# A change to a kernel

A Trainium2 kernel in raw Bass. Each change is traced through the code before it is run; then its result is given, and at the end why.

## The inputs

From the reference program:

~~~python
D_MODEL = 1024
BATCH = 1
SEQ = 128
DEPTH = 4
DEC_BATCH = 1
DEC_SEQ = 256
PAST_LEN = 128
GRID_W = 64
N_MIXERS = 3
N_ATTN_LAYERS = (DEPTH + 2) // 3
N_CONV_LAYERS = (DEPTH + 1) // 3
N_HGRN_LAYERS = DEPTH // 3
N_MOD = 9
N_NORMS = 6
D_FF = 2816
FFN_RES = 0.5
ATTN_HEADS = 16
ATTN_KV_HEADS = 4
ATTN_GROUPS = ATTN_HEADS // ATTN_KV_HEADS
HEAD_DIM = 64
ATTN_DIM = ATTN_HEADS * HEAD_DIM
WINDOW = 128
BLOCK = 128
ATTN_SCALE = HEAD_DIM ** -0.5
ROPE_BASE = 10000.0
ROPE_PAIRS_PER_AXIS = HEAD_DIM // 4
CONV_WIDTH = 3
HGRN_HEADS = 8
HGRN_DK = 128
HGRN_DV = D_MODEL // HGRN_HEADS
HGRN_FD = HGRN_HEADS * HGRN_DK
CHUNK = 16
EPS = 1e-6
kernel_name = 'hybrid_diffusion_prefix_trunk_step'
_drawn_inputs = setup_inputs
def setup_inputs(seed: int = 0) -> dict:
    key = jax.random.key(seed)
    ks = jax.random.split(key, 24)
    nrm = lambda k, shape, s: jax.random.normal(k, shape, jnp.float32) * s
    D = D_MODEL
    qkv_dim = ATTN_DIM + 2 * ATTN_KV_HEADS * HEAD_DIM
    return {
        'x_prompt': nrm(ks[0], (BATCH, SEQ, D), 1.0),
        'x_sample': nrm(ks[1], (DEC_BATCH, DEC_SEQ, D), 1.0),
        'cache_k': nrm(ks[2], (DEC_BATCH, N_ATTN_LAYERS, PAST_LEN, ATTN_KV_HEADS, HEAD_DIM), 1.0),
        'cache_v': nrm(ks[3], (DEC_BATCH, N_ATTN_LAYERS, PAST_LEN, ATTN_KV_HEADS, HEAD_DIM), 1.0),
        'state_hgrn': nrm(ks[4], (DEC_BATCH, N_HGRN_LAYERS, 2, HGRN_HEADS, HGRN_DK, HGRN_DV), 0.5),
        'c': nrm(ks[5], (DEC_BATCH, D), 1.0),
        'c_ctx': nrm(ks[6], (D,), 1.0),
        'w_ada': nrm(ks[7], (DEPTH, D, N_MOD * D), 0.5 * D ** -0.5),
        'b_ada': nrm(ks[8], (DEPTH, N_MOD * D), 0.01),
        'norm_g': 1.0 + nrm(ks[9], (DEPTH, N_NORMS, D), 0.05),
        'w_ffn_in': nrm(ks[10], (DEPTH, 2, D, 2 * D_FF), D ** -0.5),
        'w_ffn_out': nrm(ks[11], (DEPTH, 2, D_FF, D), D_FF ** -0.5),
        'w_attn_qkv': nrm(ks[12], (N_ATTN_LAYERS, D, qkv_dim), D ** -0.5),
        'w_attn_o': nrm(ks[13], (N_ATTN_LAYERS, ATTN_DIM, D), ATTN_DIM ** -0.5),
        'attn_sink': nrm(ks[14], (N_ATTN_LAYERS, ATTN_HEADS), 1.0),
        'w_conv_in': nrm(ks[15], (N_CONV_LAYERS, D, 3 * D), D ** -0.5),
        'conv_w': nrm(ks[16], (N_CONV_LAYERS, CONV_WIDTH, D), CONV_WIDTH ** -0.5),
        'conv_b': nrm(ks[17], (N_CONV_LAYERS, D), 0.01),
        'w_conv_out': nrm(ks[18], (N_CONV_LAYERS, D, D), D ** -0.5),
        'w_hgrn_in': nrm(ks[19], (N_HGRN_LAYERS, D, 3 * HGRN_FD + 2 * D), D ** -0.5),
        'hgrn_lb': nrm(ks[20], (2, DEPTH, HGRN_FD), 1.0),
        'hgrn_norm_g': 1.0 + nrm(ks[21], (N_HGRN_LAYERS, HGRN_DV), 0.05),
        'w_hgrn_out': nrm(ks[22], (N_HGRN_LAYERS, D, D), D ** -0.5),
    }
def setup_inputs(seed=0):
    import zlib
    import numpy as np
    out = dict(_drawn_inputs(seed))
    spreads = {}
    factors = {'state_hgrn': 8.0, 'attn_sink': 8.0, 'conv_b': 22.205, 'hgrn_norm_g': 17.066}
    for name, (base, spread) in spreads.items():
        noise = np.random.default_rng([zlib.crc32(name.encode()), seed]).standard_normal(out[name].shape)
        drawn = base * np.exp(spread * noise) if base else spread * noise
        out[name] = jnp.asarray(drawn.astype(out[name].dtype))
    for name, factor in factors.items():
        out[name] = (out[name] * factor).astype(out[name].dtype)
    return out
~~~

## The kernel

This version passes the check below. Parts that the changes do not touch are left out, as marked.

~~~python
from contextlib import ExitStack
import numpy as np
import concourse.bass as bass
from concourse import mybir
F32 = mybir.dt.float32
F32R = mybir.dt.float32r
I32 = mybir.dt.int32
ALU = mybir.AluOpType
ACT = mybir.ActivationFunctionType
AX_X = mybir.AxisListType.X
P = 128
D = 1024
# ... lines 13 to 15 left out
NT = T // P
# ... lines 17 to 81 left out
def build(nc, ins, outs, n_sub=12):
    W = ins
    sub_kind = ["ffn", "attn", "ffn", "ffn", "conv", "ffn", "ffn", "hgrn", "ffn", "ffn", "attn", "ffn"][:n_sub]
# ... lines 85 to 129 left out
    for s in range(N_SUB):
        mine, srcs = ffn_blocks(s) if sub_kind[s] == "ffn" else mixer_blocks(s)
# ... lines 132 to 146 left out
    def ffn_number(s):
        return sub_kind[:s].count("ffn")
# ... lines 149 to 165 left out
    for s in range(N_SUB):
        for u in range(*units_of[s]):
            if sub_kind[s] != "ffn":
# ... lines 169 to 265 left out
    h_lo_last, y_made, y_var_made, y_r_made, hn_made, hn_turned = (
        sem("h_lo_last"), sem("y_made"), sem("y_var_made"), sem("y_r_made"), sem("hn_made"), sem("hn_turned"))
    hf_low, hf_high = sem("hf_low"), sem("hf_high")
    h_low_made, h_high_made, h_lo_made = sem("h_low_made"), sem("h_high_made"), sem("h_lo_made")
# ... lines 270 to 728 left out
    def gp_attn(gp, s):
        G = nc.gpsimd
        a, mi = attn_number(s), mixer_number(s)
        def cosine(n):
            kind, i = ROPE_ORDER[n]
            gp.wait_ge(rope_rot, ROPE * a + n + 1)
            if kind == "k":
                gp.wait_ge(k_dup_copied, KVH * a + i + 1)
            G.tensor_tensor(rope_dst(n), rope_dst(n), cos_t, ALU.mult).then_inc(rope_cos, 1)
        def low_part(c):
            gp.wait_ge(mix_hi_made, DC * mi + c + 1)
            G.tensor_tensor(o_lo[:, c, :], tmp[:, 2 + c % 2, :], o_hi[:, c, :].bitcast(F32),
                            ALU.subtract).then_inc(o_lo_made, 1)
        gp.wait_ge(attn_in, 16 * 5 * (a + 1))
# ... lines 743 to 788 left out
    def gp_mix(gp, ph, i):
        G = nc.gpsimd
        if ph.kind == "conv_g":
            for j in range(4):
                c = 4 * i + j
                gp.wait_ge(mix_hi_made, DC * mixer_number(ph.s) + c + 1)
                G.tensor_tensor(o_lo[:, c, :], tmp[:, j, :], o_hi[:, c, :].bitcast(F32),
                                ALU.subtract).then_inc(o_lo_made, 1)
    def gp_core(gp, s):
        if sub_kind[s] == "hgrn":
            gp_hgrn_core(gp, s)
        elif sub_kind[s] == "attn":
            gp_attn(gp, s)
# ... lines 802 to 1207 left out
    def gp_hgrn_core(gp, s):
        G = nc.gpsimd
        mi = mixer_number(s)
        gp.wait_ge(mods_made, units_end[s])
        def decays(z, i, lv):
            h = 2 * i + z
            if lv == 0:
                need(gp, q_step[z], Q_STEPS * i)
                gp.wait_ge(scr_done[z], SCORE_STEPS * i + 1)
# ... lines 1217 to 1220 left out
            else:
                gp.wait_ge(t_step[z], T_STEPS * i + 1 + lv)
# ... lines 1223 to 1225 left out
        def level(z, i, lv):
            h = 2 * i + z
            if lv < LOW:
                gp.wait_ge(scr_done[z], SCORE_STEPS * i + 1)
                gp.wait_ge(woven_made[z], LOW * i + lv + 1)
            else:
                gp.wait_ge(scr_done[z], SCORE_STEPS * i + 2 + lv)
            need(gp, k_step[z], K_STEPS * i + 2 * lv)
            if lv > 0:
                gp.wait_ge(t_step[z], T_STEPS * i + 1 + lv)
# ... lines 1236 to 1238 left out
        def norm_root(z, i):
            gp.wait_ge(var_read[z], i + 1)
            G.tensor_tensor(hg_r[z][:, 4:4 + NT], hg_r[z][:, 0:NT], m_half, ALU.pow).then_inc(root_made[z], 1)
        def low_part(z, i):
            h = 2 * i + z
            gp.wait_ge(mix_hi_made, DC * mi + h + 1)
# ... lines 1245 to 1276 left out
    def _(sp):
# ... lines 1278 to 1307 left out
        def sub_layer(s):
            b0 = first_block[s]
            slabs = {}
            if sub_kind[s] == "ffn":
# ... lines 1312 to 1314 left out
            for b in range(n_blocks(s)):
                if s > 0 or b >= 4:
                    load_block(b0 + b)
                for u, k in slabs.get(b, ()):
                    if s > 0 and sub_kind[s - 1] == "attn":
                        sp.wait_ge(pv_done, DC * (attn_number(s - 1) + 1))
                    load_ada(u, k)
                if sub_kind[s] == "attn":
                    for u in range(*units_of[s]):
                        load_unit(s, u, b)
                if sub_kind[s] == "ffn":
                    if b == n_blocks(s) - 3:
                        write_gains(s)
                elif b == (3 if sub_kind[s] == "attn" else 12):
                    sp_core_start(sp, s)
                elif sub_kind[s] == "hgrn" and b % SLOTS == 4 and b > 2 * SLOTS:
                    i = b // SLOTS - 2
                    sp_hgrn_state_out(sp, i)
                    sp_hgrn_state_in(sp, i + 1)
            if sub_kind[s] != "ffn":
                write_gains(s)
            if sub_kind[s] == "attn":
                sp_core(sp, s)
                sp.wait_ge(prob_made, HEADS * (attn_number(s) + 1))
                sp.wait_ge(pt_done, HEADS * attn_number(s) + HEADS - 1)
            if sub_kind[s] == "hgrn":
                for z in range(2):
                    sp.wait_ge(scr_done[z], SCORE_STEPS * (PAIRS - 1) + 1 + LOW)
            read_gains(s)
            if sub_kind[s] == "hgrn":
                sp_core(sp, s)
        def first_slabs(ns):
            for n in ns:
                sp.dma_start(ada_first[n][:, :], ada_src(direct_units[n // DC], n % DC)).then_inc(ada_first_in[n], 16)
        first_slabs(range(3))
        sp.dma_start(base_k[:, :], ins["k_base"]).then_inc(consts_in, 16)
        for r0, nr, src in ((CW, 24, W["conv_w"].rearrange("l j (r p) -> (l j r) p", p=P)),
                            (CB, 8, W["conv_b"].rearrange("l (r p) -> (l r) p", p=P)),
                            (CC, 8, W["c"].rearrange("b (r p) -> (b r) p", p=P)),
                            (CX, 8, W["c_ctx"].rearrange("(r p) -> r p", p=P)),
                            (LB, 64, W["hgrn_lb"].rearrange("d l (r p) -> (d l r) p", p=P)),
                            (NG, 1, W["hgrn_norm_g"])):
            sp.dma_start(vin[r0:r0 + nr, 5, :], src).then_inc(vec_in, 16)
        first_slabs(range(3, 5))
        sp.dma_start(y[:, 0, :], W["x_prompt"][0]).then_inc(x_in, 16)
        sp.dma_start(y[:, 1:3, :], W["x_sample"][0].rearrange("(t p) d -> p t d", p=P)).then_inc(x_in, 16)
        first_slabs(range(5, 2 * DC))
        for b in range(4):
            load_block(b)
        for s in range(N_SUB):
            sub_layer(s)
        def store(dst, t):
            for n in range(2):
                sp.wait_ge(y_made, 2 * NT * (N_SUB - 1) + 2 * t + n + 1)
                sp.dma_start(dst[:, columns(n)], y[:, t, columns(n)]).then_inc(out_stored, 16)
        store(outs["y_prompt"][0], 0)
        for t in (1, 2):
            store(outs["y_sample"][0, (t - 1) * P:t * P, :], t)
        sp.wait_ge(out_stored, 16 * (2 * NT + stores_until(N_SUB)))
    @blk.tensor
    def _(pe):
        mm = nc.tensor.matmul
        def in_block(b, bank):
            pe.wait_ge(w_lo_made, b + 1)
            out = psum[bank][:, 0:T]
            for k in range(DC):
                wh = w_hi[:, b % RING, k * P:(k + 1) * P]
                wl = w_lo[:, b % RING, k * P:(k + 1) * P]
                mm(out, wh, h_hi[:, k, :], start=(k == 0), stop=False)
                mm(out, wh, h_lo[:, k, :], start=False, stop=False)
                last = mm(out, wl, h_hi[:, k, :], start=False, stop=(k == DC - 1))
            last.then_inc(block_done, 1)
        def first_blocks(s, banks):
            b0, n = first_block[s], 2 * NT * (s + 1)
            for pair in range(DC // 2):
                pe.wait_ge(h_low_made if pair < 2 else h_high_made, n - 1 + pair % 2)
                rest = slice(P, T)
                for j, bank in enumerate(banks):
                    if pair == 0:
                        pe.wait_ge(w_lo_made, b0 + j + 1)
                    for k in (2 * pair, 2 * pair + 1):
                        for w in (w_hi, w_lo):
# ... lines 1397 to 1403 stand in the diff
                        last = mm(psum[bank][:, 0:T], w_hi[:, (b0 + j) % RING, k * P:(k + 1) * P], h_lo[:, k, :],
                                  start=False, stop=(k == 3), skip_group_check=True)
                    if half == 0:
                        last.then_inc(block_done, 1)
        def first_tile(s, ks=range(DC)):
            b0 = first_block[s]
            places = [(k, j) for k in ks for j in range(2)]
            if s == 0:
                places = [(k, j) for j in range(2) for k in range(DC)]
            for k, j in places:
                pe.wait_ge(h_low_made if k < 4 else h_high_made, 2 * NT * s + 2)
                pe.wait_ge(w_lo_made, b0 + j + 1)
                for w in (w_hi, w_lo):
                    mm(psum[first_banks(s)[j]][:, 0:P], w[:, (b0 + j) % RING, k * P:(k + 1) * P], h_hi[:, k, 0:P],
                       start=(k == 0 and w is w_hi), stop=False, skip_group_check=True)
        def first_banks(s):
            return (6, 7) if sub_kind[s] == "ffn" else (0, 1)
        def out_half(b, t, n, hi, lo, opens, closes):
            out = psum[2 * t + n][:, :]
            mm(out, hi[:, tokens(t)], w_hi[:, b % RING, columns(n)], start=opens, stop=False)
            mm(out, hi[:, tokens(t)], w_lo[:, b % RING, columns(n)], start=False, stop=False)
            return mm(out, lo[:, tokens(t)], w_hi[:, b % RING, columns(n)], start=False, stop=closes)
        def moving_out(s, c):
            if sub_kind[s] == "ffn":
                return h2_hi[:, c % H2, :], h2_lo[:, c % H2, :]
            return o_hi[:, c, :], o_lo[:, c, :]
        def out_ready(s, c):
            if sub_kind[s] == "ffn":
                pe.wait_ge(h2_lo_made, FC * ffn_number(s) + c + 1)
            else:
                pe.wait_ge(o_lo_made, DC * mixer_number(s) + c + 1 + CREDIT)
        def out_block(s, c, b, tiles=range(NT)):
            pe.wait_ge(w_lo_made, b + 1)
            out_ready(s, c)
            hi, lo = moving_out(s, c)
            for t in tiles:
                for n in range(2):
                    last = out_half(b, t, n, hi, lo, c == 0, False)
            if t == NT - 1:
                last.then_inc(block_done, 1)
        def turn_normed(e, t, parts=range(2)):
            for half in parts:
                pe.wait_ge(hn_made, 2 * (NT * e + t) + half + 1)
                for k in range(4 * half, 4 * half + 4):
                    last = nc.tensor.transpose(psum[2 * t + half][:, k % 4 * P:(k % 4 + 1) * P],
                                               hn[:, t % 2, k * P:(k + 1) * P], ident)
                last.then_inc(hn_turned, 1)
        def out_tail(s, chunks, b):
            e = s + 1
            order = [(n, i) for n in range(2) for i in range(TAIL)]
            late_last = [(n, i) for n in range(2) for i in range(TAIL - 1)] + [(0, TAIL - 1), (1, TAIL - 1)]
            for t in range(NT):
                for n, i in late_last if t == 0 else order:
                    if t == 0 and n == 0:
                        pe.wait_ge(w_lo_made, b + i + 1)
                        out_ready(s, chunks[i])
                    hi, lo = moving_out(s, chunks[i])
                    last = out_half(b + i, t, n, hi, lo, False, i == TAIL - 1)
                    if t == NT - 1 and n == 1:
                        last.then_inc(block_done, 1)
                    elif i == TAIL - 1:
                        last.then_inc(acc_done, 1)
                    if t == NT - 1 and n == 0 and i == 0 and e < N_SUB:
                        turn_normed(e, 0, (0,) if sub_kind[e] == "ffn" else range(2))
            if e < N_SUB:
                if sub_kind[e] == "ffn":
                    turn_normed(e, 0, (1,))
                else:
                    turn_normed(e, 1)
                if sub_kind[s] == "ffn":
                    pe.wait_ge(a_read, FC * (ffn_number(s) + 1))
                    pe.wait_ge(b_read, FC * (ffn_number(s) + 1))
                    need(pe, mods_made, units_end[s])
                if sub_kind[e] == "ffn":
                    first_tile(e, (0,))
                    turn_normed(e, 1)
                    first_tile(e, (1, 2, 4, 5, 6, 3))
                    turn_normed(e, 2)
                    first_tile(e, (7,))
                else:
# ... lines 1484 to 1515 left out
        def ffn(s):
# ... lines 1517 to 1571 left out
        for half in range(4):
# ... lines 1573 to 1591 left out
        for s in range(N_SUB):
            if sub_kind[s] == "ffn":
                ffn(s)
# ... lines 1595 to 1597 left out
    def _(act):
# ... lines 1599 to 1608 left out
            need(act, ada_turned, turned_ahead(u))
            A(ada_rows[:, :], psum[bank][:, 0:ADA_COLS], ACT.Copy).then_inc(rows_copied, 1)
        def ffn(s):
            b0, n0 = first_block[s], FC * ffn_number(s)
            split_to = 6
            for f in range(FC):
                for b in range(split_to, at_a(f) + 6):
                    split(b0 + b)
                split_to = max(split_to, at_a(f) + 6)
                act.wait_ge(block_done, b0 + at_a(f) + 1)
                need(act, b_read, n0 + f - 1)
                A(tmp[:, f % 2, :], psum[6][:, 0:T], ACT.Silu).then_inc(a_read, 1)
                split(b0 + split_to)
                split_to += 1
            for b in range(split_to, n_blocks(s) + 2):
                split(b0 + b)
        def mixer(s):
            b0, n_in = first_block[s], in_blocks[s]
            if sub_kind[s] == "attn":
                load_table(ACT.Exp)
                act_attn(act, s, split, ada_copy)
            for ph in phases[s]:
                if ph.kind == "hgrn":
                    act_hgrn(act, s, split)
                if ph.kind in ("hgrn", "qkv"):
                    continue
                for i in range(ph.groups):
                    for half in range(2):
                        act_mix(act, ph, i, half)
                        p = ph.block0 - b0 + 4 * i + 2 * half
                        split(b0 + p + 6)
                        split(b0 + p + 7)
            for c in range(6, DC - TAIL + 6):
                split(b0 + n_in + c)
        def out_squares(e, t, n):
            s = e - 1
            if t < NT - 1 or n == 0:
                act.wait_ge(acc_done, acc_number(s, t, n))
            else:
                act.wait_ge(block_done, first_block[e])
            number = square_number(e, t, n, False)
            act.wait_ge(squares_made, number - 2)
            A(junk[number % 3], psum[2 * t + n][:, :], ACT.Square, scale=1.0 / 32,
              accum_out=o_ss[:, 2 * t + n:2 * t + n + 1]).then_inc(squares_made, 1)
        def y_squares(e, t):
            for n in range(2):
                if e == 0:
                    act.wait_ge(x_in, 32)
                else:
                    act.wait_ge(y_made, 2 * (NT * (e - 1) + t) + n + 1)
                number = square_number(e, t, n, True)
                need(act, squares_made, number - 2)
                A(junk[number % 3], y[:, t, columns(n)], ACT.Square, scale=1.0 / 32,
                  accum_out=y_ss[:, 2 * t + n:2 * t + n + 1]).then_inc(squares_made, 1)
        def modulate(e, t, half):
            act.wait_ge(hn_turned, 2 * (NT * e + t) + half + 1)
            act.wait_ge(s_ready, e + 1)
            act.wait_ge(mods_made, 3 * e + 2)
            if t == NT - 1 and half == 0:
                act.wait_ge(h_low_made, 2 * NT * (e + 1))
            g = group_of(t)
            for k in range(4 * half, 4 * half + 4):
                last = A(hf[:, t, k, :], psum[2 * t + half][:, k % 4 * P:(k % 4 + 1) * P], ACT.Identity,
                         bias=mod[:, 3 * e * DC + k, g:g + 1], scale=s_cols[:, k, g:g + 1])
            last.then_inc(hf_high if half else hf_low, 1)
        def load_table(function):
            A(small[:, 28:29], ones[:, 0:1], function)
        def boundary(e):
            if e > 0 and sub_kind[e - 1] in ("attn", "hgrn"):
                load_table(ACT.Silu)
            if e == N_SUB:
                for t in range(NT):
                    out_squares(e, t, 0)
                    out_squares(e, t, 1)
            elif e > 0:
                out_squares(e, 0, 0)
                out_squares(e, 0, 1)
                y_squares(e, 0)
                out_squares(e, 1, 0)
                out_squares(e, 1, 1)
# ... lines 1689 to 1698 stand in the diff
            else:
                y_squares(e, 0)
                ada_copy(2, 6)
                y_squares(e, 1)
                y_squares(e, 2)
                ada_copy(0, 6)
                for t in range(NT - 1):
                    modulate(e, t, 0)
                    modulate(e, t, 1)
                modulate(e, 2, 1)
                modulate(e, 2, 0)
            if e < N_SUB:
                for b in range(2, 6):
                    split(first_block[e] + b)
        def turn_copy(n, dst, src):
            act.wait_ge(turn_done, n + 1)
            A(dst, src, ACT.Copy).then_inc(turn_copied_a, 1)
        bias_rows = W["b_ada"].rearrange("l (r p) -> (l r) p", p=P)
        gain_rows = W["norm_g"].rearrange("l n (r p) -> (l n r) p", p=P)
        for n, (src, r0, nr) in enumerate(((bias_rows, 0, 128), (bias_rows, 128, 128), (bias_rows, 256, 32),
                                           (gain_rows, 0, 128), (gain_rows, 128, 64))):
            act.dma_start(vin[0:nr, n, :], src[r0:r0 + nr, :]).then_inc(vec_in, 16)
        for n, dst in ((1, b_cols[:, 128:256]), (3, g_cols[:, 0:128]), (5, misc[:, :])):
            turn_copy(n, dst, psum[n % 4][:, 0:VEC_ROWS[n]])
        act.wait_ge(turn_copied_a, 3)
        act.wait_ge(cond_made, 1)
        A(cond[:, :, 0], misc[:, CX:CX + DC], ACT.Silu).then_inc(cond_made, 1)
        A(cond[:, :, 1], misc[:, CC:CC + DC], ACT.Silu).then_inc(cond_made, 1)
        for s in range(N_SUB):
            boundary(s)
            if sub_kind[s] == "ffn":
                ffn(s)
            else:
                mixer(s)
        boundary(N_SUB)
    @blk.vector
    def _(dve):
        V = nc.vector
        def split(b):
            if b >= len(blocks):
                return
            dve.wait_ge(w_hi_made, b + 1)
            V.tensor_tensor(w_lo[:, b % RING, :], raw[:, b % RAW, :], w_hi[:, b % RING, :].bitcast(F32),
                            ALU.subtract).then_inc(w_lo_made, 1)
        def round_first(b):
            dve.wait_ge(raw_landed[b % RAW], 16 * (b // RAW + 1))
            V.tensor_copy(w_hi[:, b % RING, :], raw[:, b % RAW, :]).then_inc(w_hi_made, 1)
        def ada_add(half, bank):
            u = half // 2
            dve.wait_ge(ada_used, 2 * direct_units.index(u) + 2)
            dve.wait_ge(rows_copied, direct_units.index(u) + 1)
            V.tensor_tensor(ada_rows[:, :], psum[bank][:, 0:ADA_COLS], ada_rows[:, :], ALU.add).then_inc(rows_made, 1)
        def fold_slab(u, k):
            n = slab_number[u, k]
            dve.wait_ge(ada_landed[n % (DC // 2)], 16 * (n // (DC // 2) + 1))
            if k == 0:
                need(dve, sums_made, sum_number[u] - 1)
            for g in range(2):
                slab, c, acc = ada_raw[:, n % (DC // 2), :], cond[:, k, g:g + 1], fold[:, g, :]
                if k == 0:
                    V.tensor_scalar(acc, slab, c, None, ALU.mult).then_inc(fold_made, 1)
                else:
                    dve.wait_ge(fold_made, fold_number[u, k] - 3 + g)
                    V.scalar_tensor_tensor(out=acc, in0=slab, scalar=c, in1=acc, op0=ALU.mult,
                                           op1=ALU.add).then_inc(fold_made, 1)
        def fold_sum(u):
            dve.wait_ge(fold_made, fold_number[u, DC - 1])
            need(dve, ada_turned, u)
            V.tensor_reduce(fold_sums[:, :, :], fold[:, :, :].rearrange("p g (b i) -> p g b i", i=32), AX_X, ALU.add,
                            apply_transpose=True).then_inc(sums_made, 1)
        def mod_add(u, bank, at=0):
            dve.wait_ge(ada_turned, turned_ahead(u) + 1)
            bias = b_cols[:, mod_cols(u)].unsqueeze(2).to_broadcast([P, DC, 2])
            V.tensor_tensor(mod[:, mod_cols(u), :], psum[bank][:, at:at + 2 * DC].rearrange("p (c g) -> p c g", g=2),
                            bias, ALU.add).then_inc(mods_made, 1)
        def ffn(s):
            b0, n0 = first_block[s], FC * ffn_number(s)
            sums, folds = sums_of(s), folds_of(s)
            split_to = 6
            for f in range(FC):
# ... lines 1779 to 1805 left out
                if ph.kind in ("hgrn", "qkv"):
                    continue
                for i in range(ph.groups):
                    for half in range(2):
                        dve_mix(dve, ph, i, half)
                        p = ph.block0 - b0 + 4 * i + 2 * half
                        split(b0 + p + 6)
                        split(b0 + p + 7)
            for c in range(6, DC - TAIL + 6):
                split(b0 + n_in + c)
        def variance(ss, var, t, made):
            V.tensor_scalar(var[:, t:t + 1], ss[:, 2 * t:2 * t + 1], EPS, ss[:, 2 * t + 1:2 * t + 2], ALU.add,
                            ALU.add).then_inc(made, 1)
        def gated(e, t, n):
            s = e - 1
            dve.wait_ge(g_landed, 16 * e)
            dve.wait_ge(squares_made, square_number(e, t, n, False) + 1)
            V.tensor_tensor(og[:, t % 2, columns(n)], psum[2 * t + n][:, :], g_rows[:, group_of(t), columns(n)],
                            ALU.mult).then_inc(og_made, 1)
        def out_variance(e, t):
            dve.wait_ge(squares_made, square_number(e, t, 1, False) + 1)
            variance(o_ss, o_var_t, t, o_var_made)
        def residual(e, t):
            dve.wait_ge(og_made, 2 * (NT * (e - 1) + t) + 2)
            dve.wait_ge(o_r_made, NT * (e - 1) + t + 1)
            for n in range(2):
                V.scalar_tensor_tensor(out=y[:, t, columns(n)], in0=og[:, t % 2, columns(n)],
                                       scalar=o_r[:, t:t + 1], in1=y[:, t, columns(n)], op0=ALU.mult,
                                       op1=ALU.add).then_inc(y_made, 1)
        def y_variance(e, t):
            dve.wait_ge(squares_made, square_number(e, t, 1, True) + 1)
            variance(y_ss, y_var_t, t, y_var_made)
        def normed(e, t):
            dve.wait_ge(y_r_made, NT * e + t + 1)
            need(dve, y_made, 2 * (NT * (e - 1) + t) + 2 if e > 0 else 0)
            need(dve, hn_turned, 2 * (NT * e + t) - 2)
            for n in range(2):
                V.tensor_scalar(hn[:, t % 2, columns(n)], y[:, t, columns(n)], y_r[:, t:t + 1], None,
                                ALU.mult).then_inc(hn_made, 1)
        def hi_of(e, t, half):
            dve.wait_ge(hf_high if half else hf_low, NT * e + t + 1)
            ks = slice(4 * half, 4 * half + 4)
            V.tensor_copy(h_hi[:, ks, tokens(t)], hf[:, t, ks, :]).then_inc(h_high_made if half else h_low_made, 2)
        def hi_last(e, half):
            t, g = NT - 1, group_of(NT - 1)
            dve.wait_ge(hn_turned, 2 * (NT * e + t) + half + 1)
            dve.wait_ge(s_ready, e + 1)
            dve.wait_ge(mods_made, 3 * e + 2)
            if half == 1:
                dve.wait_ge(hf_high, NT * e + t + 1)
            for k in range(4 * half, 4 * half + 4):
                last = V.tensor_scalar(h_hi[:, k, tokens(t)], psum[2 * t + half][:, k % 4 * P:(k % 4 + 1) * P],
                                       s_cols[:, k, g:g + 1], mod[:, 3 * e * DC + k, g:g + 1], ALU.mult, ALU.add)
                if k % 2 == 1:
                    last.then_inc(h_high_made if half else h_low_made, 1)
        def lo_last(e, half):
            t, ks = NT - 1, slice(4 * half, 4 * half + 4)
            dve.wait_ge(hf_high if half else hf_low, NT * e + t + 1)
            dve.wait_ge(h_high_made if half else h_low_made, 2 * NT * (e + 1))
            V.tensor_tensor(h_lo[:, ks, tokens(t)], hf[:, t, ks, :], h_hi[:, ks, tokens(t)].bitcast(F32),
                            ALU.subtract).then_inc(h_lo_last, 1)
        def boundary(e):
            if e == 0:
                for t in range(NT):
                    y_variance(e, t)
                for t in range(NT):
                    normed(e, t)
                for u in (1, 0):
                    ada_add(2 * u + 1, 6)
                    mod_add(u, 7)
                round_first(0)
                split(0)
                hi_of(e, 0, 0)
                round_first(1)
                hi_of(e, 0, 1)
                split(1)
                hi_of(e, 1, 0)
                hi_last(e, 0)
                hi_of(e, 1, 1)
                hi_last(e, 1)
# ... lines 1886 to 1891 stand in the diff
                residual(e, 0)
                y_variance(e, 0)
                normed(e, 0)
                gated(e, 1, 0)
                out_variance(e, 1)
                gated(e, 1, 1)
                residual(e, 1)
                hi_of(e, 0, 0)
# ... lines 1900 to 1914 stand in the diff
            else:
                for t in range(NT):
                    gated(e, t, 0)
                    out_variance(e, t)
                    gated(e, t, 1)
                    residual(e, t)
            if e < N_SUB:
                for b in range(2, 6):
                    split(first_block[e] + b)
        def turn_copy(n, dst, src):
            dve.wait_ge(turn_done, n + 1)
            V.tensor_copy(dst, src).then_inc(turn_copied_v, 1)
        V.memset(cond[:, :, :], 0.0).then_inc(cond_made, 1)
        V.memset(ones[:, :], 1.0).then_inc(consts_set, 1)
        V.memset(m_half, -0.5).then_inc(consts_set, 1)
        for x in range(4):
            dve.sem_inc(bank_free[x], 1)
        for n, dst in ((0, b_cols[:, 0:128]), (2, b_cols[:, 256:288]), (4, g_cols[:, 128:192])):
            turn_copy(n, dst, psum[n % 4][:, 0:VEC_ROWS[n]])
        dve.wait_ge(turn_copied_v, 2)
        dve.wait_ge(turn_copied_a, 1)
        for s in range(N_SUB):
            boundary(s)
            if sub_kind[s] == "ffn":
                ffn(s)
            else:
                mixer(s)
        boundary(N_SUB)
    @blk.gpsimd
    def _(gp):
        G = nc.gpsimd
        cols_n = [0]
        def scale_gains(s):
            gp.wait_ge(mods_made, 3 * s + 2 if s > 0 else 1)
            for signal, n in ((h_low_made, 2 * NT * s), (h_high_made, 2 * NT * s), (hf_low, NT * s), (hf_high, NT * s)):
                need(gp, signal, n)
            g = g_cols[:, norm_col(s, 0):norm_col(s, 0) + DC].unsqueeze(2).to_broadcast([P, DC, 2])
            n = cols_n[0] = cols_n[0] + 1
            G.tensor_tensor(s_cols[:, :, :], mod[:, mod_cols(3 * s + 1), :], g, ALU.mult).then_inc(cols_step, 1)
            gp.wait_ge(cols_step, n)
            G.tensor_tensor(s_cols[:, :, :], s_cols[:, :, :], g, ALU.add).then_inc(s_ready, 1)
        def out_gains(s):
            gp.wait_ge(mods_made, 3 * s + 3)
            need(gp, g_written, 16 * s)
            g = g_cols[:, norm_col(s, 1):norm_col(s, 1) + DC].unsqueeze(1).to_broadcast([P, 2, DC])
            m = mod[:, mod_cols(3 * s + 2), :].rearrange("p c g -> p g c")
            if s % 3 == 1:
                G.tensor_tensor(g_out[:, :, :], m, g, ALU.mult).then_inc(g_ready, 1)
                return
            n = cols_n[0] = cols_n[0] + 1
            G.tensor_tensor(g_out[:, :, :], m, g, ALU.mult).then_inc(cols_step, 1)
            gp.wait_ge(cols_step, n)
            G.tensor_scalar(g_out[:, :, :], g_out[:, :, :], 0.5, None, ALU.mult).then_inc(g_ready, 1)
        def gains(s):
            out_gains(s)
            if s + 1 < N_SUB:
                scale_gains(s + 1)
        def out_root(e, t):
            gp.wait_ge(o_var_made, NT * (e - 1) + t + 1)
            G.tensor_tensor(o_r[:, t:t + 1], o_var_t[:, t:t + 1], m_half[:, 0:1], ALU.pow).then_inc(o_r_made, 1)
        def y_root(e, t):
            gp.wait_ge(y_var_made, NT * e + t + 1)
            G.tensor_tensor(y_r[:, t:t + 1], y_var_t[:, t:t + 1], m_half[:, 0:1], ALU.pow).then_inc(y_r_made, 1)
        def lo_half(e, t, half):
            gp.wait_ge(h_high_made if half else h_low_made, 2 * (NT * e + t) + 2)
            ks = slice(4 * half, 4 * half + 4)
            G.tensor_tensor(h_lo[:, ks, tokens(t)], hf[:, t, ks, :], h_hi[:, ks, tokens(t)].bitcast(F32),
                            ALU.subtract).then_inc(h_lo_made, 1)
        def boundary(e):
            if e == 0:
                for t in range(NT):
                    y_root(e, t)
                scale_gains(0)
                for half in (1, 0):
                    for t in range(NT - 1):
                        lo_half(e, t, half)
            elif e < N_SUB:
# ... lines 1992 to 2001 stand in the diff
        def ffn(s):
            n0 = FC * ffn_number(s)
            for f in range(FC):
                if f == FC - TAIL:
                    gains(s)
                gp.wait_ge(h2_hi_made, n0 + f + 1)
                G.tensor_tensor(h2_lo[:, f % H2, :], tmp[:, 2 + f % 2, :], h2_hi[:, f % H2, :].bitcast(F32),
                                ALU.subtract).then_inc(h2_lo_made, 1)
        def mixer(s):
            for ph in phases[s]:
                if ph.kind == "conv_g":
                    gains(s)
                for i in range(ph.groups):
                    gp_mix(gp, ph, i)
            if sub_kind[s] == "hgrn":
                gains(s)
            elif sub_kind[s] == "attn":
                out_gains(s)
            gp_core(gp, s)
            if sub_kind[s] == "attn":
                scale_gains(s + 1)
        gp.sem_inc(o_lo_made, CREDIT)
        gp.wait_ge(turn_copied_a, 2)
        gp.wait_ge(turn_copied_v, 3)
        gp.wait_ge(consts_set, 2)
        for s in range(N_SUB):
            boundary(s)
            if sub_kind[s] == "ffn":
                ffn(s)
            else:
                mixer(s)
        boundary(N_SUB)
    block_ctx.__exit__(None, None, None)
    sem_stack.close()
    psum_stack.close()
INPUTS = ["x_prompt", "x_sample", "cache_k", "cache_v", "state_hgrn", "c", "c_ctx", "w_ada", "b_ada", "norm_g",
          "w_ffn_in", "w_ffn_out", "w_attn_qkv", "w_attn_o", "attn_sink", "w_conv_in", "conv_w", "conv_b",
          "w_conv_out", "w_hgrn_in", "hgrn_lb", "hgrn_norm_g", "w_hgrn_out"]
OUTPUTS = [("y_prompt", (1, TP, D)), ("y_sample", (1, TS, D)), ("new_k", (1, 2, TP, KVH, HD)),
           ("new_v", (1, 2, TP, KVH, HD)), ("new_state", (1, 1, 2, HG, P, P))]
def kernel(**inputs):
    import concourse.bacc as bacc
    from concourse.bass_utils import run_bass_kernel_spmd
    nc = bacc.Bacc("TRN2", target_bir_lowering=False, num_devices=1)
    arrays = {name: np.ascontiguousarray(inputs[name]) for name in INPUTS}
    arrays.update(host_constants())
    ins = {name: nc.dram_tensor(name, a.shape, mybir.dt.from_np(a.dtype), kind="ExternalInput").ap()
           for name, a in arrays.items()}
    outs = {name: nc.dram_tensor(name, shape, F32, kind="ExternalOutput").ap() for name, shape in OUTPUTS}
    build(nc, ins, outs)
    results = run_bass_kernel_spmd(nc, [arrays], core_ids=[0]).results[0]
    return tuple(results[name] for name, _ in OUTPUTS)
~~~

## The check

Each version is built for the chip and then run in the instruction-level simulator with its race detector on. The run must end, and the outputs must be finite and agree with the reference within bounds. A version can fail by a data race, a semaphore race, a deadlock, NaN or inf, wrong values, a read of memory that it has not written, or a refusal by the build. The simulator fills memory that was never written with NaN and refuses most reads of bytes that still belong to an earlier tile. The race detector takes semaphore waits and drains, with what follows from them, as order. Queue order serves between TensorE's matmuls and transposes, except in the row-tile case below; on another engine it does not order a compute instruction's write after an earlier compute instruction's read, whatever the distance. It also counts as data races, when nothing orders them, two engines on one PSUM bank and 32-partition quadrant, reads included; two matmuls from different row tiles of one tiling mode into one bank and quadrant; and two Pool instructions in which different Q7 cores both read or both write the same 16 partitions, the cores being counted from each operand's start partition. A wait on an engine's compute instruction covers its earlier compute instructions. Most reads of SBUF or PSUM bytes last written under another tensor's name are refused, padding included.

## Change 1, to the kernel above

~~~diff
--- before.py
+++ after.py
@@ -1397,7 +1397,10 @@
                             mm(psum[bank][:, rest], w[:, (b0 + j) % RING, k * P:(k + 1) * P], h_hi[:, k, rest],
                                start=False, stop=False, skip_group_check=True)
             for half in (1, 0):
-                pe.wait_ge(h_lo_made, (NT - 1) * (2 * (s + 1) - half))
+                if half == 1 and s > 0 and sub_kind[s] == "ffn":
+                    pe.wait_ge(h_lo_made, 2 * (NT - 1) * (s + 1) - 1)
+                else:
+                    pe.wait_ge(h_lo_made, (NT - 1) * (2 * (s + 1) - half))
                 pe.wait_ge(h_lo_last, 2 * (s + 1) - half)
                 for j, bank in enumerate(banks):
                     for k in range(4 * half, 4 * half + 4):
@@ -1689,10 +1692,16 @@
                 modulate(e, 0, 0)
                 y_squares(e, 1)
                 out_squares(e, 2, 0)
-                out_squares(e, 2, 1)
-                modulate(e, 0, 1)
-                y_squares(e, 2)
-                modulate(e, 1, 0)
+                if sub_kind[e] == "ffn":
+                    out_squares(e, 2, 1)
+                    modulate(e, 0, 1)
+                    y_squares(e, 2)
+                    modulate(e, 1, 0)
+                else:
+                    modulate(e, 0, 1)
+                    out_squares(e, 2, 1)
+                    modulate(e, 1, 0)
+                    y_squares(e, 2)
                 modulate(e, 1, 1)
                 modulate(e, 2, 1)
                 modulate(e, 2, 0)
@@ -1886,6 +1895,7 @@
                 lo_last(e, 1)
                 lo_last(e, 0)
             elif e < N_SUB:
+                ahead = sub_kind[e] != "ffn"
                 gated(e, 0, 0)
                 out_variance(e, 0)
                 gated(e, 0, 1)
@@ -1900,15 +1910,24 @@
                 y_variance(e, 1)
                 normed(e, 1)
                 gated(e, 2, 0)
+                if ahead:
+                    hi_of(e, 0, 1)
                 out_variance(e, 2)
                 gated(e, 2, 1)
                 residual(e, 2)
-                hi_of(e, 0, 1)
+                if ahead:
+                    hi_of(e, 1, 0)
+                else:
+                    hi_of(e, 0, 1)
                 y_variance(e, 2)
                 normed(e, 2)
-                hi_of(e, 1, 0)
-                hi_last(e, 0)
-                hi_of(e, 1, 1)
+                if ahead:
+                    hi_of(e, 1, 1)
+                    hi_last(e, 0)
+                else:
+                    hi_of(e, 1, 0)
+                    hi_last(e, 0)
+                    hi_of(e, 1, 1)
                 hi_last(e, 1)
                 lo_last(e, 1)
                 lo_last(e, 0)
@@ -1992,10 +2011,16 @@
                 for t in range(NT):
                     out_root(e, t)
                     y_root(e, t)
-                gp.wait_ge(h_high_made, 2 * (NT * e + NT - 2) + 2)
-                for half in (1, 0):
+                if sub_kind[e] == "ffn":
+                    gp.wait_ge(hn_made, 2 * NT * (e + 1))
                     for t in range(NT - 1):
-                        lo_half(e, t, half)
+                        for half in (1, 0):
+                            lo_half(e, t, half)
+                else:
+                    gp.wait_ge(h_high_made, 2 * (NT * e + NT - 2) + 2)
+                    for half in (1, 0):
+                        for t in range(NT - 1):
+                            lo_half(e, t, half)
             else:
                 for t in range(NT):
                     out_root(e, t)
~~~

### Trace

**Step 1. The hunks.**
- PE `first_blocks`: for an ffn with s > 0, the half 1 wait on `h_lo_made` goes from 2·(2(s+1)−1) = 4s+2 to 4s+3. It guards reads of `h_lo`.
- ACT `boundary`: for a mixer e, the order becomes `modulate(0,1)`, `out_squares(2,1)`, `modulate(1,0)`, `y_squares(2)`. It touches banks 1, 5 and 2, and `hf_high`, `hf_low`, `squares_made`.
- DVE `boundary`: `ahead` is true for a mixer.
- DVE again: `hi_of(0,1)` moves behind `gated(2,0)`, `hi_of(1,0)` behind `residual(2)`, and `hi_of(1,1)` in front of `hi_last(0)`. It touches `h_hi`, `h_low_made`, `h_high_made`.
- Pool `boundary`: for an ffn the opening wait becomes `hn_made` ≥ 6(e+1), and the loop runs tile outside, half inside. It touches `h_lo` and `h_lo_made`. Mixers keep the old form.

**Step 2. Does the new PE count match the new Pool order?** Each boundary adds four to `h_lo_made` (two tiles, two halves), so 4e stand before boundary e.
- For e = 2 (ffn) the values are 9 = (t0, half 1), 10 = (t0, half 0), 11 = (t1, half 1), 12 = (t1, half 0).
- PE half 1 reads `h_lo[:, 4..7, 0:T]`, so it needs 9 and 11. Its wait is 2·2·3−1 = 11, which covers both.
- Half 0 waits for 2·6 = 12, all four.
- For e = 11 the values are 45 to 48, with waits 47 and 48.
- For s = 0 the Pool keeps half outside: 1 and 2 are half 1, and the `else` wait is 2.
- For mixers the Pool order is also the old one, and the old formula stays in the `else`.

Tile 2 comes from DVE `lo_last(e,1)` and then `lo_last(e,0)`. The wait `h_lo_last` ≥ 2(s+1)−half still matches. Only the Pool increments `h_lo_made`, so no other increment can meet the wait.

**Step 3. Did the removed Pool wait protect anything for an ffn?** The old wait `h_high_made` ≥ 6e+4 covered `hi_of(e,1,1)`. Each `lo_half` carries its own wait, `h_high_made` or `h_low_made` ≥ 2(3e+t)+2.
- For t0 half 1 that is 6e+2, reached by `hi_of(e,0,1)`, which itself waited on `hf_high` ≥ 3e+1. Both `hf` and `h_hi` are therefore written before the subtract.
- For t1 half 1 it is 6e+4, reached by `hi_of(e,1,1)`. For t0 and t1 half 0, `h_low_made` 6e+2 and 6e+4 are reached by `hi_of(0,0)` and `hi_of(1,0)`.

The two signals rise in tile order: `hi_of` adds 2 and `hi_last` adds 1 twice.

Can the earlier write to `h_lo` meet PE reads of the previous sub-layer? `hf_high` follows `hn_turned`, a transpose that PE issues in or after the last output blocks. The PE notes state that matmuls complete in program order, so the old reads are finished. The new sub-layer's `first_tile` reads only `h_hi`.

**Step 4. Can the new `hn_made` wait stall?** 6(e+1) is reached by DVE `normed(e,2)`. That needs `y_r_made` 3e+3, and the Pool issues `y_root(e,2)` in the loop above the wait. `normed(e,2)` needs no `h_lo`. The chain ends.

The next overwrite of `hf` is `modulate(e+1,...)`, which waits for `s_ready` ≥ e+2. `scale_gains` issues that on the Pool after these `lo_half` reads and waits `cols_step` in between. The sub-layer's own PE reads of `h_lo` also stand between, so the Pool reads are ordered before the rewrite.

**Step 5. ACT order for a mixer, say e = 1.** `modulate(1,0,1)` waits for `hn_turned` ≥ 2·3+2 = 8. For a mixer, `out_tail` calls `turn_normed(e, 0, range(2))` at t = 2, n = 0, i = 0, and both halves are transposed there. The transposes need `hn_made` 7 and 8, from `normed(1,0)`, which DVE issues before `gated(1,1,0)`. PE does not need `out_squares(2,1)` to go on, so ACT is not held in a cycle. An ffn turns half 1 only after the tail, and there the old ACT order remains.

`modulate(1,1,0)` waits for `hn_turned` ≥ 9. PE reaches it in `turn_normed(e,1)` after the tail, with `hn_made` 9 from `normed(1,1)`, issued on DVE before `gated(2,0)`. It does not wait on `residual(2)`.

Do the square numbers still hold? `square_number` is left out. The relative order of the squares, out(2,0), out(2,1), y(2,0), y(2,1), is the same before and after; only modulates move between them. The junk slots and the `number - 2` waits therefore keep their pairing.

**Step 6. DVE order for the same mixer.**
- `hi_of(0,1)` waits for `hf_high` 3e+1. ACT gives it after `y_squares(1)` and `out_squares(2,0)`. Those need `residual(1)` and the accumulation, both available before this DVE point.
- `out_variance(2)` then waits for `out_squares(2,1)`, which follows `modulate(0,1)` on ACT. No return edge.
- `hi_of(1,0)` waits for `modulate(1,0)`, which stands before `y_squares(2)`. `residual(2)` is already issued, so `y_squares(2)` can follow and `y_variance(2)` completes.
- `hi_of(1,1)` waits for `modulate(1,1)`, whose `hn_turned` 6e+4 belongs to `turn_normed(e,1)`.
- `hi_last(0)` waits for tile 2's transposes. `modulate(2,1)` comes first on ACT, and `modulate(2,0)` waits for `h_low_made` 6(e+1). `hi_last(1)` waits for `hf_high` 3e+3. This handover is unchanged.

**Step 7. PSUM banks.** `modulate(0,1)` reads bank 1 while PE fills bank 5 and DVE reads bank 4 in `gated(2,0)`: different banks. `gated(0,1)`, the earlier DVE reader of bank 1, precedes `normed(0)` and so the transpose. `modulate(1,0)` reads bank 2 while DVE reads bank 5: also different. `hi_last(0)` reads bank 4, against ACT on banks 3 or 5.

`first_tile` of a mixer writes banks 0 and 1, and its first k waits for `h_low_made` and `w_lo_made`, not for `h_high_made`. Could that meet `modulate(0,1)` on bank 1? The mixer branch of `out_tail` is left out. In program order `modulate(0,1)` and `hi_of(0,1)` both come earlier than before, and `hi_of(0,1)` still precedes `normed(2)`, so a PE wait on `normed(2)` still covers them.

**Step 8. Did any count cover work that moved behind it?** In a mixer, `h_high_made` 6e+4 once implied `hi_last(0)`, and now it does not. The Pool wait with that value leads only to tiles 0 and 1, and `hi_of(1,0)` is still earlier. `first_blocks` waits for `h_low_made` n−1 and n by itself before the low pairs. `lo_last` waits for the full 6(e+1). Left-out mixer PE lines might rest on that value; nothing printed does.

**Step 9. Weighing.** No fault is found. The riskiest new access is PE's half 1 read of `h_lo` for tile 1 under the reordered Pool loop. It is closed by `pe.wait_ge(h_lo_made, 2 * (NT - 1) * (s + 1) - 1)`. The rest of the doubt lies in the left-out mixer branch of PE. The forecast is a pass.

Verdict before the run: it passes the check (chance of passing: 88 in 100).

### Result

The version passed the check. It also gave the right result on a Trainium2 chip.

## Why change 1 passed

A near version failed with a data race:

~~~text
RaceCondition: Single-core race (core 0)
READ(h_lo_51) without proper synchronization with prior op WRITE(h_lo_51) which is Pool instruction #83, but this READ is only synchronized with Pool instructions through #82.
Prior Instruction I-32618 :  PL TensorTensor wait:S[h_high_made]>=16 out=[dt.float32r@h_lo_51_set+1664:[[3072, 128], [384, 4], [1, 128]]] in=[dt.float32@hf_61_set+1536:[[3072, 128], [1, 512]], dt.float32@h_hi_50_set+1664:[[3072, 128], [384, 4], [1, 128]]] op=AluOpType.subtract  update:S[h_lo_made]++1
[cut]
~~~

From that version to this one:

~~~diff
--- before.py
+++ after.py
@@ -1398,5 +1398,8 @@
                                start=False, stop=False, skip_group_check=True)
             for half in (1, 0):
-                pe.wait_ge(h_lo_made, (NT - 1) * (2 * (s + 1) - half))
+                if half == 1 and s > 0 and sub_kind[s] == "ffn":
+                    pe.wait_ge(h_lo_made, 2 * (NT - 1) * (s + 1) - 1)
+                else:
+                    pe.wait_ge(h_lo_made, (NT - 1) * (2 * (s + 1) - half))
                 pe.wait_ge(h_lo_last, 2 * (s + 1) - half)
                 for j, bank in enumerate(banks):
~~~

The tightest place is PE's half 1 read of `h_lo` in `first_blocks`. For an ffn with s > 0, the Pool now makes tile 0 half 1, tile 0 half 0, tile 1 half 1, then tile 1 half 0. At e = 2 these raise `h_lo_made` to 9, 10, 11 and 12. Half 1 needs both 9 and 11, and `pe.wait_ge(h_lo_made, 2 * (NT - 1) * (s + 1) - 1)` waits for 11.

The near version differs only in that line and waits for (NT − 1)·(2·3 − 1) = 10. Its message names the Pool write with `wait:S[h_high_made]>=16`. Since 2(3e + t) + 2 = 16, that is e = 2, t = 1. The output offset 1664 = 4·384 + 128 is k = 4, tile 1. So the racing write is tile 1 half 1, the one that raises the count to 11, and the read was ordered only through the instruction before it. The reader is likely a half 1 matmul of `first_blocks(2, ...)`; the cut message does not print it.

In the kernel before the change, the Pool ran half outside, so 10 meant that both half 1 pieces were done.

The deciding rule is in the message: a read must be synchronized with the prior write. The values come from the code.

The trace in hindsight. The forecast was right. Step 2 decided it: it listed 9 to 12 in the new Pool order and matched PE's 11 to tile 1 half 1, exactly the write the near version missed. The pass settles, for the check, the doubts that rested on left-out lines: `square_number` and the junk slots in step 5, the mixer branch of `out_tail` and its overwrite of banks 0 and 1 in step 7, and the mixer PE lines that might lean on `h_high_made` in step 8. The chip run gave the right result too, though it does not prove each ordering by itself.

To carry over. When a change reorders the instructions that increment a counting semaphore, list which piece each value now stands for and recompute every wait that uses a partial count, since the same number may cover different data.
